# A change to a kernel

A Trainium2 kernel in Tile. Each change is traced through the code before it is run; then its result is given, and at the end why.

## The inputs

From the reference program:

~~~python
D_MODEL = 1024
BATCH = 1
SEQ = 1024
DEPTH = 2
DEC_BATCH = 8
DEC_SEQ = 1
PAST_LEN = 8192
PAGE_SIZE = 128
N_EVEN = (DEPTH + 1) // 2
N_ODD = DEPTH // 2
HGRN_WIDTH = D_MODEL // 2
HGRN_EXPAND = 128
HGRN_HEADS = HGRN_WIDTH // HGRN_EXPAND
HGRN_DK = HGRN_EXPAND
HGRN_DV = HGRN_WIDTH // HGRN_HEADS
HGRN_CHUNK = 64
CONF_WIDTH = D_MODEL - HGRN_WIDTH
CONF_KERNEL = 31
SC_WIDTH = D_MODEL
SC_KERNEL = 3
D_FF = 256 * math.ceil(8 * D_MODEL / 3 / 256)
EVEN_IN = 4 * HGRN_WIDTH + 2 * CONF_WIDTH
ALPHA = (2 * DEPTH) ** 0.25
BETA = (8 * DEPTH) ** -0.25
LN_EPS = 1e-5
RMS_EPS = 1e-6
kernel_name = "hgrn2_conformer_shortconv_hybrid_step"
_drawn_inputs = setup_inputs
def setup_inputs(seed: int = 0) -> dict:
    key = jax.random.key(seed)
    ks = jax.random.split(key, 32)
    nrm = lambda k, shp, s: jax.random.normal(k, shp, jnp.float32) * s
    d = D_MODEL
    even_col_scale = jnp.concatenate([
        jnp.ones((2 * HGRN_WIDTH,)), jnp.full((HGRN_WIDTH,), BETA), jnp.ones((HGRN_WIDTH,)),
        jnp.full((CONF_WIDTH,), BETA), jnp.ones((CONF_WIDTH,))]).astype(jnp.float32)
    sc_col_scale = jnp.concatenate([jnp.ones((2 * SC_WIDTH,)), jnp.full((SC_WIDTH,), BETA)]).astype(jnp.float32)
    return {
        "x_prompt": nrm(ks[0], (BATCH, SEQ, d), 1.0),
        "x_sample": nrm(ks[1], (DEC_BATCH, DEC_SEQ, d), 1.0),
        "state_hgrn": nrm(ks[2], (N_EVEN, DEC_BATCH, HGRN_HEADS, HGRN_DK, HGRN_DV), 0.3),
        "state_conf": nrm(ks[3], (N_EVEN, DEC_BATCH, CONF_KERNEL - 1, CONF_WIDTH), 0.5),
        "state_sconv": nrm(ks[4], (N_ODD, DEC_BATCH, SC_KERNEL - 1, SC_WIDTH), 0.5),
        "w_in_even": nrm(ks[5], (N_EVEN, d, EVEN_IN), d ** -0.5) * even_col_scale,
        "w_out_even": nrm(ks[6], (N_EVEN, HGRN_WIDTH + CONF_WIDTH, d), (HGRN_WIDTH + CONF_WIDTH) ** -0.5 * BETA),
        "hgrn_lb_logits": nrm(ks[7], (N_EVEN, HGRN_WIDTH), 0.1),
        "hgrn_gnorm_w": 1.0 + nrm(ks[8], (N_EVEN, HGRN_DV), 0.05),
        "conf_dw_w": nrm(ks[9], (N_EVEN, CONF_KERNEL, CONF_WIDTH), CONF_KERNEL ** -0.5),
        "conf_dw_b": nrm(ks[10], (N_EVEN, CONF_WIDTH), 0.02),
        "conf_ln_w": 1.0 + nrm(ks[11], (N_EVEN, CONF_WIDTH), 0.05),
        "conf_ln_b": nrm(ks[12], (N_EVEN, CONF_WIDTH), 0.02),
        "sc_w_in": nrm(ks[13], (N_ODD, d, 3 * SC_WIDTH), d ** -0.5) * sc_col_scale,
        "sc_conv_w": nrm(ks[14], (N_ODD, SC_KERNEL, SC_WIDTH), SC_KERNEL ** -0.5),
        "sc_w_out": nrm(ks[15], (N_ODD, SC_WIDTH, d), SC_WIDTH ** -0.5 * BETA),
        "ffn_w1": nrm(ks[16], (DEPTH, d, D_FF), d ** -0.5),
        "ffn_w3": nrm(ks[17], (DEPTH, d, D_FF), d ** -0.5 * BETA),
        "ffn_w2": nrm(ks[18], (DEPTH, D_FF, d), D_FF ** -0.5 * BETA),
        "ln_mix_w": 1.0 + nrm(ks[19], (DEPTH, d), 0.05),
        "ln_mix_b": nrm(ks[20], (DEPTH, d), 0.02),
        "ln_ffn_w": 1.0 + nrm(ks[21], (DEPTH, d), 0.05),
        "ln_ffn_b": nrm(ks[22], (DEPTH, d), 0.02),
    }
def setup_inputs(seed=0):
    import zlib
    import numpy as np
    out = dict(_drawn_inputs(seed))
    spreads = {}
    factors = {'hgrn_gnorm_w': 4.875, 'conf_dw_b': 3.933, 'conf_ln_w': 4.021, 'conf_ln_b': 8.0}
    for name, (base, spread) in spreads.items():
        noise = np.random.default_rng([zlib.crc32(name.encode()), seed]).standard_normal(out[name].shape)
        drawn = base * np.exp(spread * noise) if base else spread * noise
        out[name] = __import__('jax').numpy.asarray(drawn.astype(out[name].dtype))
    for name, factor in factors.items():
        out[name] = (out[name] * factor).astype(out[name].dtype)
    return out
~~~

## The kernel

This version passes the check below.

~~~python
from contextlib import ExitStack
import numpy as np
import concourse.bass as bass
import concourse.tile as tile
from concourse import mybir
from concourse._compat import with_exitstack
F32 = mybir.dt.float32
F32R = mybir.dt.float32r
U8 = mybir.dt.uint8
AF = mybir.ActivationFunctionType
ALU = mybir.AluOpType
PSUM = bass.MemoryType.PSUM
P = 128
D = 1024
SEQ = 1024
NS = 8
T = SEQ + NS
CH = ((0, 384), (384, 768), (768, 1032))
NK = D // P
DFF = 2816
NF = DFF // P
ALPHA = 4.0 ** 0.25
LN_EPS = 1e-5
RMS_EPS = 1e-6
DK = 128
KW = 31
O_BUFS = 8
W_BUFS = 3
SM_BUFS = 3
H_BUFS = 16
SL_BUFS = 6
R_BUFS = 4
WARM = 16
NFIRST = 3
M1 = 2
HD_BUFS = 12
HB_BUFS = 18
HC_BUFS = 24
TP_BUFS = 4
LATER = 1500
DVE_AFFINE = (0,)
DVE_AFFINE_LAST = (5, 6, 7)
SCRIPT = ("S00 C00 X1 C20 S10 C10 S20 G20 C30 S30 X2 C0b S0b G00 G30 G10 L0 Y0 S1b C1b P0 N0 S2b U U U "
          "U C2b S3b D C3b U U U U G01 D G21 G3b G11 L1 G02 G12 G22 R1 L2 Y1 P1 Y2 R2 N1 P2 N2")
NEARLY = 4 * SCRIPT.count("D")
LEVELS = (1, 2, 4, 8, 16, 32, 64)
V_LNMW, V_LNMB, V_LNFW, V_LNFB = 0, 16, 32, 48
V_DWB, V_CLW, V_CLB, V_GN, V_LB, V_SC, V_DW = 64, 68, 72, 76, 77, 81, 105
NV = V_DW + KW * 4
@with_exitstack
def trunk(ctx: ExitStack, tc: tile.TileContext, xT, win0, wout0, win1, wout1, w1, w3, w2, vecs, sh, scf, ssc,
          masks, eye, yT, hp, cp_o, sp_o, hs, cs_o, ss_o):
    nc = tc.nc
    VE, SC, GP, PE = nc.vector, nc.scalar, nc.gpsimd, nc.tensor
    const = ctx.enter_context(tc.tile_pool(name="const", bufs=1))
    big = ctx.enter_context(tc.tile_pool(name="big", bufs=1))
    lnp = ctx.enter_context(tc.tile_pool(name="lnp", bufs=2))
    wsp = ctx.enter_context(tc.tile_pool(name="wsp", bufs=W_BUFS))
    mmp = ctx.enter_context(tc.tile_pool(name="mmp", bufs=8 - SM_BUFS, space=PSUM))
    smp = ctx.enter_context(tc.tile_pool(name="smp", bufs=SM_BUFS, space=PSUM))
    r0, r2 = (big.tile([P, NK, CH[c][1] - CH[c][0]], F32, name=f"r{c}") for c in (0, 2))
    rc = [r0, None, r2]
    ut = r2.rearrange("p k t -> p (k t)")
    hid = []
    X = [[big.tile([P, 4, 384], F32R, name=f"x{c}{n}") for n in ("ha", "hb", "la", "lb")] for c in (0, 1)]
    x2h = big.tile([P, NK, CH[2][1] - CH[2][0]], F32R, name="x2h")
    x2l = big.tile([P, NK, CH[2][1] - CH[2][0]], F32R, name="x2l")
    def xp(k, c):
        if c == 2:
            return x2h[:, k, :], x2l[:, k, :]
        return X[c][k // 4][:, k % 4, :], X[c][2 + k // 4][:, k % 4, :]
    def load_r(c):
        a, b = CH[c]
        if c == 1:
            rc[1] = big.tile([P, NK, 384], F32, name="r1")
        nc.sync.dma_start(rc[c], xT[:, NK * a:NK * b].rearrange("p (k t) -> p k t", k=NK))
    def load_x(c, n):
        a, b = CH[c]
        src = xT[:, NK * a:NK * b].rearrange("p (k t) -> p k t", k=NK)
        for k in range(0, NK, n):
            if c == 0:
                raw = rc[0][:, k:k + n]
            else:
                raw = wsp.tile([P, NK * P], F32, name="raw", bufs=R_BUFS)
                raw = raw[:, :n * (b - a)].rearrange("p (k t) -> p k t", k=n)
            nc.sync.dma_start(raw, src[:, k:k + n, :])
            for j in range(n):
                split(*xp(k + j, c), raw[:, j])
            yield
    def split(hi, lo, src):
        SC.copy(hi, src)
        VE.tensor_tensor(lo, src, hi.bitcast(F32), ALU.subtract)
    wpools = [wsp]
    def unit_tiles():
        pool = wpools.pop(0)
        wpools.append(pool)
        raw = pool.tile([P, NK * P], F32, name="raw", bufs=R_BUFS if pool is wsp else W_BUFS)
        return raw.rearrange("p (k f) -> p k f", f=P), *(pool.tile([P, NK, P], F32R, name=n, bufs=W_BUFS) for n in ("wh", "wl"))
    def load_unit(src, kt, n=NK):
        raw, wh, wl = unit_tiles()
        src = src.rearrange("p (k f) -> p k f", f=P)
        for k in range(0, kt, n):
            e = min(k + n, kt)
            nc.sync.dma_start(raw[:, k:e], src[:, k:e])
            split(wh[:, k:e], wl[:, k:e], raw[:, k:e])
        return wh, wl, kt
    def mm(unit, c, parts=None):
        wh, wl, kt = unit
        ps = mmp.tile([P, 512], F32, name="mm")[:, :CH[c][1] - CH[c][0]]
        for k in range(kt):
            h, l = (parts or xp)(k, c)
            PE.matmul(ps, wl[:, k, :], h, start=k == 0, stop=False)
            PE.matmul(ps, wh[:, k, :], l, start=False, stop=False)
            PE.matmul(ps, wh[:, k, :], h, start=False, stop=k == kt - 1)
        return ps
    on1k = const.tile([P, P], F32, name="on1k")
    VE.memset(on1k, 1.0 / D)
    warm = smp.tile([P, 512], F32, name="sm")
    for _ in range(WARM):
        PE.matmul(warm[:, :P], on1k, on1k, start=True, stop=True)
    first_x = load_x(0, 2)
    next(first_x)
    first_unit = [load_unit(win0[4], NK, 4)]
    for _ in first_x:
        pass
    vec = const.tile([P, NV], F32, name="vec")
    nc.gpsimd.dma_start(vec, vecs)
    ident = const.tile([P, P], F32, name="ident")
    nc.gpsimd.dma_start(ident, eye)
    layer0 = ctx.enter_context(ExitStack())
    own = layer0.enter_context(tc.tile_pool(name="own", bufs=1))
    mk = own.tile([P, 7, 192], U8, name="mk")
    mkd = own.tile([P, 384], U8, name="mkd")
    mraw = big.tile([P, 8, 64], F32, name="mraw", tag="r1")
    nc.gpsimd.dma_start(mraw, masks)
    on512 = own.tile([P, P], F32, name="on512")
    VE.memset(on512, 1.0 / 512)
    ones = const.tile([P, 1], F32, name="ones")
    VE.memset(ones, 1.0)
    mhalf = const.tile([P, 8], F32, name="mhalf")
    VE.memset(mhalf, -0.5)
    GP.tensor_copy(mk.rearrange("p l (c i) -> p l c i", i=64),
                   mraw[:, 0:7, :].unsqueeze(2).broadcast_to([P, 7, 3, 64]))
    GP.tensor_copy(mkd.rearrange("p (c i) -> p c i", i=P), ident.unsqueeze(1).broadcast_to([P, 3, P]))
    lbl = vec[:, V_LB:V_LB + 4]
    lb = const.tile([P, 4], F32, name="lb")
    oml = const.tile([P, 4], F32, name="oml")
    lbt = const.tile([P, 4], F32, name="lbt")
    VE.tensor_tensor(lb, lbl, lbl, ALU.subtract)
    SC.activation(lbt, lb, AF.Exp)
    VE.reciprocal(lb, lbt)
    VE.tensor_tensor(lbt, lb, lbt, ALU.mult)
    VE.tensor_tensor(lb, lbt, lbt, ALU.subtract)
    VE.tensor_scalar(oml, lb, -1.0, 1.0, ALU.mult, ALU.add)
    def col(i):
        return vec[:, i:i + 1]
    def rsqrt_small(dst, src, scale, eps, n, p=P):
        VE.tensor_scalar(dst, src, scale, eps, ALU.mult, ALU.add)
        GP.tensor_tensor(dst, dst, mhalf[:p, :n], ALU.pow)
    steps = []
    def tick():
        if steps and next(steps[0], steps) is steps:
            steps.pop(0)
    def finish():
        while steps:
            tick()
    def begin(g):
        steps.append(g)
        if len(steps) == 1:
            tick()
    def normalise(pairs, w, onesm, denom, last=False):
        acc = lnp.tile([P, 2, 384], F32, name="acc")
        mu = smp.tile([P, 512], F32, name="sm")[:, :w]
        n = len(pairs) - last
        VE.tensor_tensor(acc[:, :, :w], pairs[0], pairs[1], ALU.add)
        for v2 in pairs[2:n]:
            VE.tensor_tensor(acc[:, :, :w], acc[:, :, :w], v2, ALU.add)
        VE.tensor_tensor(acc[:, 0, :w], acc[:, 0, :w], acc[:, 1, :w], ALU.add)
        PE.matmul(mu, onesm, acc[:, 0, :w], start=True, stop=not last)
        if last:
            VE.tensor_tensor(acc[:, 1, :w], pairs[-1][:, 0], pairs[-1][:, 1], ALU.add)
            PE.matmul(mu, onesm, acc[:, 1, :w], start=False, stop=True)
        yield
        nb = 4 if w == 384 else 3
        bw = w // nb
        st = smp.tile([P, 512], F32, name="sm")
        rs = lnp.tile([P, 4], F32, name="rs")
        acc2 = lnp.tile([P, 2, 384], F32, name="acc")
        for j, v2 in enumerate(pairs):
            VE.tensor_tensor(v2, v2, mu.unsqueeze(1).broadcast_to([P, 2, w]), ALU.subtract)
            if j == 0:
                sq = acc2
            elif last and j == 2:
                sq = lnp.tile([P, 2, 384], F32, name="acc")
            else:
                sq = lnp.tile([P, 2, 384], F32, name="sq", bufs=1)
            SC.square(sq[:, :, :w], v2)
            if j and not last:
                VE.tensor_tensor(acc2[:, :, :w], acc2[:, :, :w], sq[:, :, :w], ALU.add)
            if last or j == len(pairs) - 1:
                z = sq if last else acc2
                VE.tensor_tensor(z[:, 0, :w], z[:, 0, :w], z[:, 1, :w], ALU.add)
                for i in range(nb):
                    k = 4 * i + j if last else i
                    PE.matmul(st[:bw, k:k + 1], z[:, 0, i * bw:(i + 1) * bw], ones, start=True, stop=True)
        var = st[:bw, :nb]
        if last:
            var = rs[:bw, :nb]
            VE.tensor_reduce(var, st[:bw, :4 * nb].rearrange("p (i j) -> p i j", j=4), mybir.AxisListType.X, ALU.add)
        rsqrt_small(rs[:bw, :nb], var, 1.0 / denom, LN_EPS, nb, bw)
        yield
        pb = smp.tile([P, 512], F32, name="sm")[:, :w]
        for i in range(nb):
            PE.matmul(pb[:, i * bw:(i + 1) * bw], rs[:bw, i:i + 1].broadcast_to([bw, P]), ident[:bw, :bw],
                      start=True, stop=True)
        for j, v2 in enumerate(pairs):
            VE.tensor_tensor(v2, v2, pb.unsqueeze(1).broadcast_to([P, 2, w]), ALU.mult)
            if j % 2:
                yield
    def layer_norm(c, wi, bi, out=None):
        a, b = CH[c]
        view = rc[c]
        last = out is not None and c == 2
        yield from normalise([view[:, j:j + 2, :] for j in range(0, NK, 2)], b - a, on1k, D, last)
        for k in range(NK):
            v = view[:, k, :]
            if k in (DVE_AFFINE_LAST if last else DVE_AFFINE):
                VE.tensor_scalar(v, v, col(wi + k), col(bi + k), ALU.mult, ALU.add)
            else:
                SC.activation(v, v, AF.Identity, bias=col(bi + k), scale=col(wi + k))
            if out is None:
                split(*xp(k, c), v)
            elif k % 2:
                nc.sync.dma_start(out[:, NK * a:NK * b].rearrange("p (k t) -> p k t", k=NK)[:, k - 1:k + 1, :],
                                  view[:, k - 1:k + 1, :])
            if k % 2:
                yield
    def residual(m, c, ps, first):
        v = rc[c][:, m, :]
        if first:
            VE.scalar_tensor_tensor(v, v, ALPHA, ps, ALU.mult, ALU.add)
        else:
            VE.tensor_tensor(v, v, ps, ALU.add)
    def out_proj(wsrc, chunks):
        for m in range(NK):
            u = load_unit(wsrc[m], NK)
            for c in chunks:
                residual(m, c, mm(u, c), True)
            tick()
    def ffn_up(tile_of, l, m, chunks, put, table=True):
        sl = {}
        u = load_unit(w1[l, m], NK)
        for c in chunks:
            s = tile_of(CH[c][1] - CH[c][0])
            ps = mm(u, c)
            if table:
                SC.activation(s, ps, AF.Silu)
            else:
                SC.activation(s, ps, AF.Sigmoid)
                VE.tensor_tensor(s, ps, s, ALU.mult)
            sl[c] = s
        tick()
        u = load_unit(w3[l, m], NK)
        for c in chunks:
            s = sl[c]
            VE.tensor_tensor(s, mm(u, c), s, ALU.mult)
            split(*put(m, c), s)
        tick()
    def ffn_down(l, ms, chunks, get, first):
        n = len(ms)
        for m in range(NK):
            u = load_unit(w2[l, m][:, ms[0] * P:(ms[0] + n) * P], n)
            for c in chunks:
                ps = mm(u, c, lambda k, c: get(ms[k], c))
                residual(m, c, ps, c in first)
    with tc.tile_pool(name="hg", bufs=1) as hg, tc.tile_pool(name="hg2", bufs=2) as hg2:
        S_end = hg.tile([P, 4, P], F32, name="S_end")
        sc_bufs = [hg.tile([P, 384], F32, name=f"sc{i}") for i in range(2)]
        for t in sc_bufs:
            VE.memset(t, 0.0)
        uhist = hg.tile([P, 4, 30], F32, name="uhist")
        ctile = {}
        uts_used = {1: [], 2: []}
        otile = {}
        def hgrn(h, g, f, q, k, v):
            nch = 2 if g == 2 else 3
            W = nch * P
            sc_buf = sc_bufs[h % 2]
            fp, qp, kp = f[:, :W], q[:, :W], k[:, :W]
            ps = smp.tile([P, 512], F32, name="sm")
            for c in range(nch):
                s = slice(c * P, (c + 1) * P)
                PE.matmul(ps[:, s], kp[:, s], qp[:, s], start=True, stop=True)
            VE.copy_predicated(sc_buf[:, :W], mkd[:, :W], ps[:, :W])
            VE.tensor_tensor(qp, qp, fp, ALU.mult)
            tots = hg.tile([P, 384], F32, name="tots")
            tot, off = fp, 0
            for li, hh in enumerate(LEVELS):
                nb = W // (2 * hh)
                ps = smp.tile([P, 512], F32, name="sm")
                sr = P - hh if hh >= 8 else P
                for c in range(nch):
                    qr = qp[:, c * P:(c + 1) * P].rearrange("p (b two i) -> p b two i", two=2, i=hh)[:, :, 1, :]
                    PE.matmul(ps[:sr, c * 64:(c + 1) * 64].rearrange("p (b i) -> p b i", i=hh),
                              kp[:, c * P:c * P + sr], qr, start=True, stop=True)
                if hh == 64:
                    SC.copy(sc_buf[0:64, :W].rearrange("p (c t) -> p c t", c=nch)[:, :, 64:P],
                            ps[0:64, :W // 2].rearrange("p (c t) -> p c t", c=nch))
                else:
                    dst = sc_buf[:sr, :W].rearrange("p (b two i) -> p b two i", two=2, i=hh)[:, :, 1, :]
                    VE.copy_predicated(dst, mk[:sr, li, :W // 2].rearrange("p (b i) -> p b i", i=hh),
                                       ps[:sr, :W // 2].rearrange("p (b i) -> p b i", i=hh))
                t2 = tot.rearrange("p (b two) -> p b two", two=2)
                q4 = qp.rearrange("p (b two i) -> p b two i", two=2, i=hh)[:, :, 1, :]
                k4 = kp.rearrange("p (b two i) -> p b two i", two=2, i=hh)[:, :, 0, :]
                VE.tensor_tensor(q4, q4, t2[:, :, 0:1].broadcast_to([P, nb, hh]), ALU.mult)
                VE.tensor_tensor(k4, k4, t2[:, :, 1:2].broadcast_to([P, nb, hh]), ALU.mult)
                ntot = tots[:, off:off + nb]
                VE.tensor_tensor(ntot, t2[:, :, 0], t2[:, :, 1], ALU.mult)
                tot, off = ntot, off + nb
            Vt = hg.tile([P, 3, P], F32, name="Vt", bufs=2)
            Kt = hg.tile([P, 3, P], F32, name="Kt", bufs=2)
            for src, dst in ((v, Vt), (kp, Kt)):
                ps = smp.tile([P, 512], F32, name="sm")
                for c in range(nch):
                    PE.transpose(ps[:, c * P:(c + 1) * P], src[:, c * P:(c + 1) * P], ident)
                SC.copy(dst[:, :nch, :], ps[:, :W].rearrange("p (c k) -> p c k", k=P))
            Ss = hg.tile([P, 3, P], F32, name="Ss", bufs=2)
            ps = smp.tile([P, 512], F32, name="sm")
            for c in range(nch):
                PE.matmul(ps[:, c * P:(c + 1) * P], Kt[:, c, :], Vt[:, c, :], start=True, stop=True)
            S_prev = S_end[:, h, :]
            prev = None if g == 0 else S_prev
            for c in range(nch):
                u = ps[:, c * P:(c + 1) * P]
                dst = Ss[:, c, :]
                if prev is None:
                    SC.copy(dst, u)
                else:
                    VE.scalar_tensor_tensor(dst, prev, tot[:, c:c + 1], u, ALU.mult, ALU.add)
                prev = dst
            o = hg.tile([P, 384], F32, name="o", bufs=O_BUFS)
            rs = hg2.tile([P, 6], F32, name="hrs")
            po = smp.tile([P, 512], F32, name="sm")
            for c in range(nch):
                s = slice(c * P, (c + 1) * P)
                S0 = Ss[:, c - 1, :] if c else (None if g == 0 else S_prev)
                PE.matmul(po[:, s], sc_buf[:, s], Vt[:, c, :], start=True, stop=S0 is None)
                if S0 is not None:
                    PE.matmul(po[:, s], qp[:, s], S0, start=False, stop=True)
                osq = hg2.tile([P, P], F32, name="osq")
                SC.activation(osq, po[:, s], AF.Square, accum_out=rs[:, c:c + 1])
            SC.copy(o[:, :W], po[:, :W])
            rsqrt_small(rs[:, :nch], rs[:, :nch], 1.0 / P, RMS_EPS, nch)
            for c in range(nch):
                s = slice(c * P, (c + 1) * P)
                SC.activation(o[:, s], o[:, s], AF.Copy, scale=rs[:, c:c + 1])
            SC.copy(S_prev, Ss[:, nch - 1, :])
            if g == 2:
                nc.sync.dma_start(hp[h], S_prev)
                fs, qs, ks, vs = (z[:, W:W + NS] for z in (f, q, k, v))
                ps = smp.tile([P, 512], F32, name="sm")
                PE.transpose(ps[:NS, 0:P], vs, ident)
                PE.transpose(ps[:NS, P:2 * P], ks, ident)
                kv = hg.tile([NS, 2, P], F32, name="kv")
                SC.copy(kv, ps[:NS, 0:2 * P].rearrange("p (a k) -> p a k", k=P))
                po = smp.tile([P, 512], F32, name="sm")
                osm = o[:, W:W + NS]
                for b0 in range(0, NS, 4):
                    bs = slice(b0, b0 + 4)
                    vm = hg.tile([NS, 4, P], F32, name="vm")
                    S0t = hg.tile([P, 4, P], F32, name="S0t")
                    nc.sync.dma_start(S0t, sh[h][:, bs])
                    VE.tensor_tensor(vm, kv[:, 0:1, :].broadcast_to([NS, 4, P]),
                                     ident[:NS, bs].unsqueeze(2).broadcast_to([NS, 4, P]), ALU.mult)
                    for b in range(4):
                        SC.activation(S0t[:, b], S0t[:, b], AF.Copy, scale=fs[:, b0 + b:b0 + b + 1])
                    ps = smp.tile([P, 512], F32, name="sm")
                    pv = ps.rearrange("p (b v) -> p b v", v=P)
                    PE.matmul(pv, kv[:, 1, :], vm, start=True, stop=True)
                    VE.tensor_tensor(S0t, S0t, pv, ALU.add)
                    nc.sync.dma_start(hs[h][:, bs], S0t)
                    for b in range(4):
                        PE.matmul(po[:, b0 + b:b0 + b + 1], S0t[:, b, :], qs[:, b0 + b:b0 + b + 1], start=True, stop=True)
                SC.copy(osm, po[:, :NS])
                ssq = hg.tile([P, NS], F32, name="ssq")
                SC.square(ssq, po[:, :NS])
                st = smp.tile([P, 512], F32, name="sm")
                PE.matmul(st[:NS, 8:9], ssq, ones, start=True, stop=True)
                rsqrt_small(rs[:NS, 5:6], st[:NS, 8:9], 1.0 / P, RMS_EPS, 1, NS)
                PE.matmul(st[:, 16:16 + NS], rs[:NS, 5:6].broadcast_to([NS, P]), ident[:NS, :NS], start=True, stop=True)
                VE.tensor_tensor(osm, osm, st[:, 16:16 + NS], ALU.mult)
            otile[h, g] = o
        def head_units(h, gs):
            tiles = {g: [hg2.tile([P, 384], F32, name=n) for n in ("f", "q", "k", "v")] for g in gs}
            u = first_unit.pop() if first_unit else load_unit(win0[4 + h], NK)
            for g in gs:
                w = CH[g][1] - CH[g][0]
                f, k = tiles[g][0][:, :w], tiles[g][2][:, :w]
                ps = mm(u, g)
                SC.activation(f, ps, AF.Sigmoid)
                SC.activation(k, ps, AF.Sigmoid, scale=-1.0)
                SC.activation(f, f, AF.Identity, bias=lb[:, h:h + 1], scale=oml[:, h:h + 1])
                SC.activation(k, k, AF.Copy, scale=oml[:, h:h + 1])
            u = load_unit(win0[h], NK)
            for g in gs:
                q = tiles[g][1][:, :CH[g][1] - CH[g][0]]
                ps = mm(u, g)
                SC.activation(q, ps, AF.Sigmoid)
                VE.scalar_tensor_tensor(q, ps, DK ** -0.5, q, ALU.mult, ALU.mult)
            u = load_unit(win0[8 + h], NK)
            for g in gs:
                SC.copy(tiles[g][3][:, :CH[g][1] - CH[g][0]], mm(u, g))
            return tiles
        def put_y(k, c, y):
            split(*xp(k, c), y)
        def gate_units(h, gs):
            u = load_unit(win0[12 + h], NK)
            for g in gs:
                w = CH[g][1] - CH[g][0]
                ps = mm(u, g)
                gt = hg2.tile([P, 384], F32, name="ct")[:, :w]
                SC.activation(gt, ps, AF.Sigmoid)
                VE.scalar_tensor_tensor(gt, ps, col(V_GN), gt, ALU.mult, ALU.mult)
                o = otile[h, g]
                W = 256 if g == 2 else 384
                pt = smp.tile([P, 512], F32, name="sm")
                for c in range(0, W, P):
                    PE.transpose(pt[:, c:c + P], o[:, c:c + P], ident)
                VE.tensor_tensor(o[:, :W], pt[:, :W], gt[:, :W], ALU.mult)
                if g == 2:
                    VE.tensor_tensor(o[:, W:w], o[:, W:w], gt[:, W:w], ALU.mult)
        def conv(i, gs, u, acc):
            w = sum(CH[g][1] - CH[g][0] for g in gs)
            W = w - NS if 2 in gs else w
            VE.tensor_scalar(acc[:, :w], u[:, 30:30 + w], col(V_DW + 30 * 4 + i), col(V_DWB + i), ALU.mult, ALU.add)
            for d in range(1, KW):
                lo = d if gs[0] == 0 else 0
                VE.scalar_tensor_tensor(acc[:, lo:W], u[:, 30 + lo - d:30 + W - d], col(V_DW + (30 - d) * 4 + i),
                                        acc[:, lo:W], ALU.mult, ALU.add)
            if 2 in gs:
                st = hg.tile([P, NS, 30], F32, name="stc", tag="vm")
                nc.sync.dma_start(st, scf[i])
                nw = hg.tile([P, NS, 30], F32, name="ncs", tag="S0t")
                SC.copy(nw[:, :, 0:29], st[:, :, 1:30])
                SC.copy(nw[:, :, 29], u[:, 30 + W:30 + W + NS])
                nc.sync.dma_start(cs_o[i], nw)
                nc.sync.dma_start(cp_o[i], u[:, W:W + 30])
                dw = vec[:, V_DW:V_DW + 120].rearrange("p (j i) -> p i j", i=4)[:, i, :]
                VE.tensor_tensor(st, st, dw.unsqueeze(1).broadcast_to([P, NS, 30]), ALU.mult)
                ts = hg.tile([P, NS], F32, name="tcs")
                VE.tensor_reduce(ts, st, mybir.AxisListType.X, ALU.add)
                VE.tensor_tensor(acc[:, W:W + NS], acc[:, W:W + NS], ts, ALU.add)
        def conv_units(i, gs):
            off, w = {}, 0
            for g in gs:
                off[g] = 30 + w
                w += CH[g][1] - CH[g][0]
            if (gs, i // 2) not in ctile:
                t = hg.tile([P, 2, w], F32, name=f"cc{len(gs)}", bufs=2)
                ctile[gs, i // 2] = t
                for g in gs:
                    ctile[g, i // 2] = t[:, :, off[g] - 30:off[g] - 30 + CH[g][1] - CH[g][0]]
            n = 2112 // (30 + w)
            j = (30 + w) * (len(uts_used[len(gs)]) % n)
            uts_used[len(gs)].append(j)
            u_t = ut[:, j:j + 30 + w]
            parts = {g: u_t[:, off[g]:off[g] + CH[g][1] - CH[g][0]] for g in gs}
            u = load_unit(win0[20 + i], NK)
            for g in gs:
                SC.activation(parts[g], mm(u, g), AF.Sigmoid)
            u = load_unit(win0[16 + i], NK)
            for g in gs:
                VE.tensor_tensor(parts[g], mm(u, g), parts[g], ALU.mult)
            if gs[0]:
                SC.copy(u_t[:, 0:30], uhist[:, i, :])
            else:
                SC.copy(uhist[:, i, :], u_t[:, 384:414])
            p = tc.cur_priority
            tc.cur_priority = p + LATER
            conv(i, gs, u_t, ctile[gs, i // 2][:, i % 2, :])
            tc.cur_priority = p
        def conv_finish(g):
            w = CH[g][1] - CH[g][0]
            pairs = [ctile[g, j] for j in range(2)]
            yield from normalise(pairs, w, on512, 512)
            for i in range(4):
                v = pairs[i // 2][:, i % 2, :]
                sg = hg2.tile([P, 384], F32, name="ct")[:, :w]
                SC.activation(sg, v, AF.Sigmoid, bias=col(V_CLB + i), scale=col(V_CLW + i))
                SC.activation(v, v, AF.Identity, bias=col(V_CLB + i), scale=col(V_CLW + i))
                VE.tensor_tensor(v, v, sg, ALU.mult)
                put_y(4 + i, g, v)
                if i % 2:
                    yield
        def part(m, c):
            j = m % 4
            if not hid:
                hid.append(big.tile([P, 8, 384], F32R, name="hid", tag="r1"))
            return hid[0][:, j, :], hid[0][:, 4 + j, :]
        def rest_of_x(c):
            for _ in load_x(c, 2):
                pass
        def ct_tile(w):
            return hg2.tile([P, 384], F32, name="ct")[:, :w]
        early = 0
        for token in SCRIPT.split():
            op, gs = token[0], {"b": (1, 2)}.get(token[-1]) or (int("0" + token[1:][-1:]),)
            g, i = gs[0], int("0" + token[1:-1])
            if op == "S":
                tiles = head_units(i, gs)
                for g in gs:
                    hgrn(i, g, *tiles[g])
            elif op == "C":
                conv_units(i, gs)
            elif op == "G":
                gate_units(i, gs)
            elif op == "L":
                for _ in conv_finish(g):
                    pass
            elif op == "Y":
                for h in range(4):
                    put_y(h, g, otile[h, g][:, :CH[g][1] - CH[g][0]])
            elif op == "X":
                rest_of_x(g)
            elif op == "R":
                load_r(g)
            elif op == "P":
                out_proj(wout0, gs)
            elif op == "N":
                for _ in layer_norm(g, V_LNMW, V_LNMB):
                    pass
            elif op == "U":
                ffn_up(ct_tile, 0, early, (0,), part, False)
                early += 1
            elif op == "D":
                ffn_down(0, list(range(early - 4, early)), (0,), part, (0,) if early == 4 else ())
    layer0.close()
    ALL = (0, 1, 2)
    (X0HA, X0HB, X0LA, X0LB), (X1HA, X1HB, X1LA, X1LB) = X
    def project(pair, T, uv, out, done):
        raws = []
        for w in (*pair, None, None):
            r = wsp.tile([P, NK * P], F32, name="raw", bufs=R_BUFS).rearrange("p (k f) -> p k f", f=P)
            if w is not None:
                nc.sync.dma_start(r, w.rearrange("p (k f) -> p k f", f=P))
            raws.append(r)
        a, b, sa, sb = raws
        lo, hi = slice(0, 4), slice(4, 8)
        def parts(r, n=NK):
            wh = wsp.tile([P, NK, P], F32R, name="wh")
            wl = wsp.tile([P, NK, P], F32R, name="wl")
            split(wh[:, :n], wl[:, :n], r)
            return [(wh[:, s], wl[:, s]) for s in (lo, hi)]
        def product(w, t):
            ps = mmp.tile([P, 512], F32, name="mm")[:, :384]
            for k in range(4):
                PE.matmul(ps, w[1][:, k], t[0][:, k], start=k == 0, stop=False)
                PE.matmul(ps, w[0][:, k], t[1][:, k], start=False, stop=False)
                PE.matmul(ps, w[0][:, k], t[0][:, k], start=False, stop=k == 3)
            return ps
        def put(i, c, x, y, op):
            o = out(i, c)
            VE.tensor_tensor(o, x, y, op)
            done(i, c, o)
        A11, A12 = parts(a)
        u, v = uv
        p1 = product(A11, (X0HA, X0LA))
        SC.copy(u, p1)
        p2 = product(A12, (X0HB, X0LB))
        put(0, 0, u, p2, ALU.add)
        VE.tensor_tensor(sa[:, hi], a[:, lo], b[:, lo], ALU.add)
        VE.tensor_tensor(sa[:, lo], sa[:, hi], b[:, hi], ALU.add)
        S2, S3 = parts(sa)
        p6 = product(S2, T[2])
        VE.tensor_tensor(u, u, p6, ALU.add)
        p7 = product(S3, T[3])
        VE.tensor_tensor(v, p7, u, ALU.subtract)
        VE.tensor_tensor(sb[:, lo], sa[:, lo], a[:, hi], ALU.add)
        VE.tensor_tensor(sb[:, hi], b[:, lo], b[:, hi], ALU.add)
        S4, S1 = parts(sb)
        p3 = product(S4, (X1HB, X1LB))
        VE.tensor_tensor(u, u, p3, ALU.add)
        p5 = product(S1, (X1HA, X1LA))
        put(1, 1, v, p5, ALU.subtract)
        put(0, 1, u, p5, ALU.add)
        A22, _ = parts(b[:, hi], 4)
        p4 = product(A22, T[4])
        put(1, 0, v, p4, ALU.add)
    def add(tile, hi, lo):
        VE.tensor_tensor(tile, hi.bitcast(F32), lo.bitcast(F32), ALU.add)
    def t2_t3(T):
        for k in (slice(0, 2), slice(2, 4)):
            a, b = (lnp.tile([P, 2, 384], F32, name="acc") for _ in "ab")
            c = lnp.tile([P, 2, 384], F32, name="sq", bufs=1)
            add(a, X1HA[:, k], X1LA[:, k])
            add(b, X1HB[:, k], X1LB[:, k])
            VE.tensor_tensor(c, a, b, ALU.subtract)
            split(T[3][0][:, k], T[3][1][:, k], c)
            c = lnp.tile([P, 2, 384], F32, name="sq", bufs=1)
            add(c, X0HA[:, k], X0LA[:, k])
            VE.tensor_tensor(c, c, a, ALU.subtract)
            VE.scalar_tensor_tensor(b, c, -1.0, b, ALU.mult, ALU.subtract)
            split(T[2][0][:, k], T[2][1][:, k], b)
    def t1_t4(T):
        for k in (slice(0, 2), slice(2, 4)):
            a, b = (lnp.tile([P, 2, 384], F32, name="acc") for _ in "ab")
            c = lnp.tile([P, 2, 384], F32, name="sq", bufs=1)
            add(a, X1HA[:, k], X1LA[:, k])
            add(b, X0HA[:, k], X0LA[:, k])
            VE.tensor_tensor(a, b, a, ALU.subtract)
            split(X1HA[:, k], X1LA[:, k], a)
            add(b, X1HB[:, k], X1LB[:, k])
            VE.scalar_tensor_tensor(b, a, -1.0, b, ALU.mult, ALU.subtract)
            add(c, X0HB[:, k], X0LB[:, k])
            VE.tensor_tensor(c, c, b, ALU.add)
            split(T[4][0][:, k], T[4][1][:, k], c)
    class Swiglu:
        def __init__(self, l):
            self.l, self.parts = l, {}
        def up(self, ms, chunks):
            for m in ms:
                ffn_up(self.tmp, self.l, m, chunks, self.put)
        def norm(self, c, out=None):
            begin(layer_norm(c, V_LNFW + 8 * self.l, V_LNFB + 8 * self.l, out))
        def down(self, ms, chunks, first=()):
            n = len(ms)
            q = NK // n
            for m0 in range(0, NK, q):
                raw, wh, wl = unit_tiles()
                src = w2[self.l, m0:m0 + q][:, :, ms[0] * P:(ms[0] + n) * P].rearrange("q p f -> p q f")
                nc.sync.dma_start(raw.rearrange("p (q n) f -> p q (n f)", q=q), src)
                split(wh, wl, raw)
                for j in range(q):
                    u = wh[:, j * n:(j + 1) * n], wl[:, j * n:(j + 1) * n], n
                    for c in chunks:
                        residual(m0 + j, c, mm(u, c, lambda k, c: self.parts[ms[k], c]), c in first)
                tick()
        def head_pool(self, act):
            def put(m, c):
                t = act.tile([P, 2, 384], F32R, name="hd", bufs=HD_BUFS)[:, :, :CH[c][1] - CH[c][0]]
                self.parts[m, c] = t[:, 0], t[:, 1]
                return self.parts[m, c]
            self.put = put
            self.tmp = lambda w: act.tile([P, 386], F32, name="sl", bufs=SL_BUFS)[:, :w]
        def main_pool(self, act):
            def put(m, c):
                self.parts[m, c] = [act.tile([P, 384], F32R, name="hb", bufs=HB_BUFS)[:, :CH[c][1] - CH[c][0]]
                                    for _ in "hl"]
                return self.parts[m, c]
            self.put = put
            self.tmp = lambda w: act.tile([P, 384], F32, name="hb", bufs=HB_BUFS)[:, :w]
            self.short = lambda: act.tile([P, 384], F32, name="tp", bufs=TP_BUFS)
        def up_g(self, m):
            s = {(i, c): self.tmp(384) for i in (0, 1) for c in (0, 1)}
            def step(w, out, done):
                project((w[self.l, m], w[self.l, m + 1]), self.T, (self.short(), self.short()), out, done)
            step(w1, lambda i, c: s[i, c], lambda i, c, p: SC.activation(s[i, c], p, AF.Silu))
            yield
            def gate(i, c, p):
                VE.tensor_tensor(s[i, c], p, s[i, c], ALU.mult)
                split(*self.put(m + i, c), s[i, c])
            step(w3, lambda i, c: self.short(), gate)
            yield
        def main_g(self, first):
            before = None
            for m in range(first, NF, 2):
                steps = self.up_g(m)
                next(steps)
                if before is not None:
                    self.down((before, before + 1), (0, 1))
                next(steps)
                before = m
            self.down((before, before + 1), (0, 1))
        def tail(self, act, first, out):
            def put(m, c):
                self.parts[m, c] = [act.tile([P, 264], F32R, name="hb", bufs=HC_BUFS) for _ in "hl"]
                return self.parts[m, c]
            self.put = put
            self.tmp = lambda w: act.tile([P, 264], F32, name="hb", bufs=HC_BUFS)
            wpools.append(act)
            for m in range(first, NF, 4):
                ms = list(range(m, min(m + 4, NF)))
                self.up(ms, (2,))
                self.down(ms, (2,))
                if m == first:
                    self.norm(0, out)
                    self.norm(1, out)
            wpools.remove(act)
            finish()
            self.norm(2, out)
            if out is not None:
                finish()
    def t_pair(pool, j):
        return [pool.tile([P, 4, 384], F32R, name=f"t{j}{n}") for n in "hl"]
    F0 = Swiglu(0)
    with tc.tile_pool(name="t0", bufs=1, reuse_waits="tile") as tp:
        F0.T = {j: t_pair(tp, j) for j in (2, 3)}
        with tc.tile_pool(name="head0", bufs=1, reuse_waits="tile") as act:
            F0.head_pool(act)
            ms = list(range(NEARLY, NEARLY + 4))
            for c in ALL:
                F0.up(ms[:NFIRST], (c,))
            F0.up(ms[NFIRST:], ALL)
            F0.down(ms, ALL, (1, 2))
            for m in range(0, NEARLY, 4):
                ms = list(range(m, m + 4))
                F0.up(ms, (1, 2))
                if m == 0:
                    t2_t3(F0.T)
                p = tc.cur_priority
                F0.down(ms, (1, 2))
        with tc.tile_pool(name="main0", bufs=1, reuse_waits="tile") as act:
            F0.T[4] = t_pair(act, 4)
            F0.main_pool(act)
            q = tc.cur_priority
            tc.cur_priority = p
            t1_t4(F0.T)
            tc.cur_priority = q
            F0.main_g(NEARLY + 4)
    with tc.tile_pool(name="tail0", bufs=1, reuse_waits="tile") as act:
        F0.tail(act, NEARLY + 4, None)
    with tc.tile_pool(name="mix", bufs=1, reuse_waits="tile") as act:
        T = {j: t_pair(act, j) for j in (2, 3, 4)}
        stt = act.tile([P, NK, 2, NS], F32, name="stt")
        nc.sync.dma_start(stt, ssc)
        nws = act.tile([P, NK, 2, NS], F32, name="nws")
        SC.copy(nws[:, :, 0, :], stt[:, :, 1, :])
        nwp = act.tile([P, NK, 2], F32, name="nwp")
        zhist = act.tile([P, NK, 2], F32, name="zhist")
        zs = {(i, c): act.tile([P, 2 + CH[c][1] - CH[c][0]], F32, name=f"z{i}{c}") for c in ALL for i in range(NK)}
        def ends(i, c):
            z = zs[i, c]
            if c:
                SC.copy(z[:, 0:2], zhist[:, i, :])
            if c < 2:
                SC.copy(zhist[:, i, :], z[:, 384:386])
        def taps(i, c, y):
            w0, w1_, w2_ = (col(V_SC + 8 * j + i) for j in range(3))
            z = zs[i, c]
            w = CH[c][1] - CH[c][0]
            e = w - NS if c == 2 else w
            VE.tensor_scalar(y, z[:, 2:2 + w], w2_, None, ALU.mult)
            for d, wd in ((1, w1_), (2, w0)):
                lo = d if c == 0 else 0
                VE.scalar_tensor_tensor(y[:, lo:e], z[:, 2 + lo - d:2 + e - d], wd, y[:, lo:e], ALU.mult, ALU.add)
            if c == 2:
                s = y[:, e:w]
                VE.scalar_tensor_tensor(s, stt[:, i, 1, :], w1_, s, ALU.mult, ALU.add)
                VE.scalar_tensor_tensor(s, stt[:, i, 0, :], w0, s, ALU.mult, ALU.add)
                SC.copy(nws[:, i, 1, :], z[:, 2 + e:2 + w])
                SC.copy(nwp[:, i, :], z[:, e:2 + e])
        def two(name, bufs):
            t = lnp.tile([P, 2, 384], F32, name=name, bufs=bufs)
            return t[:, 0], t[:, 1]
        def mix1(i, chunks):
            u = load_unit(win1[8 + i], NK)
            for c in chunks:
                SC.copy(zs[i, c][:, 2:], mm(u, c))
            tick()
            u = load_unit(win1[16 + i], NK)
            ys = {}
            for c in chunks:
                z = zs[i, c]
                VE.tensor_tensor(z[:, 2:], mm(u, c), z[:, 2:], ALU.mult)
                ends(i, c)
                ys[c] = two("acc", 2)[0][:, :CH[c][1] - CH[c][0]]
                taps(i, c, ys[c])
            tick()
            u = load_unit(win1[i], NK)
            for c in chunks:
                VE.tensor_tensor(zs[i, c][:, 2:], mm(u, c), ys[c], ALU.mult)
            tick()
        def mix_g(i):
            def z(m, c):
                return zs[i + m, c][:, 2:]
            project((win1[8 + i], win1[9 + i]), T, two("acc", 2), z, lambda m, c, p: None)
            def gate(m, c, p):
                VE.tensor_tensor(z(m, c), p, z(m, c), ALU.mult)
            project((win1[16 + i], win1[17 + i]), T, two("acc", 2), lambda m, c: two("sq", 1)[0], gate)
            for m in (0, 1):
                for c in (0, 1):
                    ends(i + m, c)
            def last(m, c, p):
                taps(i + m, c, last.y)
                VE.tensor_tensor(z(m, c), p, last.y, ALU.mult)
            def out(m, c):
                o, last.y = two("sq", 1)
                return o
            project((win1[i], win1[1 + i]), T, two("acc", 2), out, last)
        def parts_of(c):
            for k in range(NK):
                split(*xp(k, c), zs[k, c][:, 2:])
        mix1(0, (0, 1))
        t2_t3(T)
        mix1(1, (0, 1))
        finish()
        t1_t4(T)
        for i in range(0, NK, 2):
            if i:
                mix_g(i)
            for j in (i, i + 1):
                mix1(j, (2,))
            if i == NK - 2:
                for c in ALL:
                    parts_of(c)
        nc.sync.dma_start(ss_o, nws)
        nc.sync.dma_start(sp_o, nwp)
    F1 = Swiglu(1)
    with tc.tile_pool(name="t1", bufs=1, reuse_waits="tile") as tp:
        F1.T = {j: t_pair(tp, j) for j in (2, 3)}
        with tc.tile_pool(name="head1", bufs=1, reuse_waits="tile") as act:
            F1.head_pool(act)
            ms = list(range(4))
            for c in ALL:
                out_proj(wout1, (c,))
                finish()
                begin(layer_norm(c, V_LNMW + 8, V_LNMB + 8))
                if c:
                    F1.up(ms[:NFIRST], (c - 1,))
            finish()
            F1.up(ms[:NFIRST], (2,))
            F1.up(ms[NFIRST:], ALL)
            t2_t3(F1.T)
            p = tc.cur_priority
            F1.down(ms, ALL, ALL)
        with tc.tile_pool(name="main1", bufs=1, reuse_waits="tile") as act:
            F1.T[4] = t_pair(act, 4)
            F1.main_pool(act)
            q = tc.cur_priority
            tc.cur_priority = p
            t1_t4(F1.T)
            tc.cur_priority = q
            F1.main_g(4)
    with tc.tile_pool(name="tail1", bufs=1, reuse_waits="tile") as act:
        F1.tail(act, 4, yT)
def _masks():
    m = np.zeros((P, 8, 64), np.float32)
    s = np.arange(P)
    for li, h in enumerate(LEVELS):
        t = np.arange(P).reshape(-1, 2, h)[:, 1, :].reshape(-1)
        ok = (s[:, None] // (2 * h) == t[None, :] // (2 * h)) & (s[:, None] % (2 * h) < h)
        m[:, li, :] = ok
    return m
def _units(w):
    K, N = w.shape
    return np.ascontiguousarray(w.reshape(K // P, P, N // P, P).transpose(2, 1, 0, 3)).reshape(N // P, P, K)
def _cols(v):
    return v.reshape(-1, P).T
def kernel(**inputs):
    import concourse.bacc as bacc
    from concourse.bass_utils import run_bass_kernel_spmd
    I = {k: np.asarray(v) for k, v in inputs.items()}
    x = np.concatenate([I["x_prompt"][0], I["x_sample"][:, 0]], axis=0)
    vecs = np.concatenate([_cols(I[n]) for n in (
        "ln_mix_w", "ln_mix_b", "ln_ffn_w", "ln_ffn_b", "conf_dw_b", "conf_ln_w", "conf_ln_b", "hgrn_gnorm_w",
        "hgrn_lb_logits", "sc_conv_w", "conf_dw_w")], axis=1)
    arrays = {
        "xT": np.concatenate([x[a:b].T.reshape(NK, P, b - a).transpose(1, 0, 2).reshape(P, -1) for a, b in CH], axis=1),
        "win0": _units(I["w_in_even"][0]), "wout0": _units(I["w_out_even"][0]),
        "win1": _units(I["sc_w_in"][0]), "wout1": _units(I["sc_w_out"][0]),
        "w1": np.stack([_units(w) for w in I["ffn_w1"]]), "w3": np.stack([_units(w) for w in I["ffn_w3"]]),
        "w2": np.stack([_units(w) for w in I["ffn_w2"]]),
        "vecs": vecs,
        "sh": I["state_hgrn"][0].transpose(1, 2, 0, 3),
        "scf": I["state_conf"][0].reshape(NS, 30, 4, P).transpose(2, 3, 0, 1),
        "ssc": I["state_sconv"][0].reshape(NS, 2, NK, P).transpose(3, 2, 1, 0),
        "masks": _masks(), "eye": np.eye(P, dtype=np.float32),
    }
    outs = {"yT": (P, NK * T), "hp": (4, P, P), "cp": (4, P, 30), "sp": (P, NK, 2), "hs": (4, P, NS, P),
            "cs": (4, P, NS, 30), "ss": (P, NK, 2, NS)}
    nc = bacc.Bacc("TRN2", target_bir_lowering=False, num_devices=1, dynamic_dma_scratch_size=4096)
    feeds, args = {}, []
    for n, a in arrays.items():
        a = np.ascontiguousarray(a)
        feeds["in_" + n] = a
        args.append(nc.dram_tensor("in_" + n, a.shape, mybir.dt.from_np(a.dtype), kind="ExternalInput").ap())
    for n, s in outs.items():
        args.append(nc.dram_tensor("out_" + n, s, F32, kind="ExternalOutput").ap())
    with tile.TileContext(nc) as tc:
        trunk(tc, *args)
    res = run_bass_kernel_spmd(nc, [feeds], core_ids=[0]).results[0]
    g = {n: np.asarray(res["out_" + n]) for n in outs}
    y = np.concatenate([g["yT"][:, NK * a:NK * b].reshape(P, NK, b - a).transpose(1, 0, 2).reshape(D, b - a)
                        for a, b in CH], axis=1)
    return (
        np.ascontiguousarray(y[:, :SEQ].T)[None],
        np.ascontiguousarray(y[:, SEQ:].T)[:, None],
        g["hp"][None, None],
        np.ascontiguousarray(g["cp"].reshape(512, 30).T)[None, None],
        np.ascontiguousarray(g["sp"].transpose(2, 1, 0).reshape(2, D))[None, None],
        np.ascontiguousarray(g["hs"].transpose(2, 0, 1, 3))[None],
        np.ascontiguousarray(g["cs"].transpose(2, 3, 0, 1).reshape(NS, 30, 512))[None],
        np.ascontiguousarray(g["ss"].transpose(3, 2, 1, 0).reshape(NS, 2, D))[None],
    )
~~~

## The check

Each version is built for the chip and then run in the instruction-level simulator with its race detector on. The run must end, and the outputs must be finite and agree with the reference within bounds. A version can fail by a data race, a semaphore race, a deadlock, NaN or inf, wrong values, a read of memory that it has not written, or a refusal by the build. The simulator fills memory that was never written with NaN and refuses most reads of bytes that still belong to an earlier tile. Tile gives a tile its slot at its first write; tiles of one tag take their slots in the order in which the code first writes them, while other ready work may be reordered; a deadlock over slots is found when the kernel is built.

## Change 1, to the kernel above

~~~diff
--- before.py
+++ after.py
@@ -753,18 +753,20 @@
         def two(name, bufs):
             t = lnp.tile([P, 2, 384], F32, name=name, bufs=bufs)
             return t[:, 0], t[:, 1]
-        def mix1(i, chunks):
+        def z_of(i, chunks):
             u = load_unit(win1[8 + i], NK)
             for c in chunks:
                 SC.copy(zs[i, c][:, 2:], mm(u, c))
             tick()
             u = load_unit(win1[16 + i], NK)
-            ys = {}
             for c in chunks:
                 z = zs[i, c]
                 VE.tensor_tensor(z[:, 2:], mm(u, c), z[:, 2:], ALU.mult)
+        def y_of(i, chunks):
+            ys = {}
+            for c in chunks:
                 ends(i, c)
-                ys[c] = two("acc", 2)[0][:, :CH[c][1] - CH[c][0]]
+                ys[c] = act.tile([P, 264], F32, name="y2") if c == 2 else two("acc", 2)[0]
                 taps(i, c, ys[c])
             tick()
             u = load_unit(win1[i], NK)
@@ -781,6 +783,10 @@
             for m in (0, 1):
                 for c in (0, 1):
                     ends(i + m, c)
+            for j in (i, i + 1):
+                y_of(j, (2,))
+            if i == NK - 2:
+                parts_of(2)
             def last(m, c, p):
                 taps(i + m, c, last.y)
                 VE.tensor_tensor(z(m, c), p, last.y, ALU.mult)
@@ -791,19 +797,40 @@
         def parts_of(c):
             for k in range(NK):
                 split(*xp(k, c), zs[k, c][:, 2:])
-        mix1(0, (0, 1))
-        t2_t3(T)
-        mix1(1, (0, 1))
+        def t_steps():
+            for k in (0, 2):
+                (B11, B21), (B12, B22) = ((rc[c][:, k:k + 2], rc[c][:, 4 + k:6 + k]) for c in (0, 1))
+                ks = slice(k, k + 2)
+                a, b = (lnp.tile([P, 2, 384], F32, name="acc") for _ in "ab")
+                VE.tensor_tensor(a, B12, B22, ALU.subtract)
+                split(T[3][0][:, ks], T[3][1][:, ks], a)
+                yield
+                VE.tensor_tensor(b, B11, B12, ALU.subtract)
+                split(X1HA[:, ks], X1LA[:, ks], b)
+                yield
+                a = lnp.tile([P, 2, 384], F32, name="sq", bufs=1)
+                VE.scalar_tensor_tensor(a, b, -1.0, B22, ALU.mult, ALU.subtract)
+                split(T[2][0][:, ks], T[2][1][:, ks], a)
+                yield
+                b = lnp.tile([P, 2, 384], F32, name="acc")
+                VE.tensor_tensor(b, B21, a, ALU.add)
+                split(T[4][0][:, ks], T[4][1][:, ks], b)
+                yield
+        for i in (0, 1):
+            z_of(i, (0, 1))
+            y_of(i, (0, 1))
         finish()
-        t1_t4(T)
-        for i in range(0, NK, 2):
-            if i:
-                mix_g(i)
-            for j in (i, i + 1):
-                mix1(j, (2,))
-            if i == NK - 2:
-                for c in ALL:
-                    parts_of(c)
+        begin(t_steps())
+        for i in range(NK):
+            z_of(i, (2,))
+            tick()
+            if i < 2:
+                y_of(i, (2,))
+        finish()
+        for i in range(2, NK, 2):
+            mix_g(i)
+        parts_of(0)
+        parts_of(1)
         nc.sync.dma_start(ss_o, nws)
         nc.sync.dma_start(sp_o, nwp)
     F1 = Swiglu(1)
@@ -812,14 +839,14 @@
         with tc.tile_pool(name="head1", bufs=1, reuse_waits="tile") as act:
             F1.head_pool(act)
             ms = list(range(4))
-            for c in ALL:
+            for c in (2, 0, 1):
                 out_proj(wout1, (c,))
                 finish()
                 begin(layer_norm(c, V_LNMW + 8, V_LNMB + 8))
-                if c:
-                    F1.up(ms[:NFIRST], (c - 1,))
+            F1.up(ms[:NFIRST], (2,))
+            F1.up(ms[:NFIRST], (0,))
             finish()
-            F1.up(ms[:NFIRST], (2,))
+            F1.up(ms[:NFIRST], (1,))
             F1.up(ms[NFIRST:], ALL)
             t2_t3(F1.T)
             p = tc.cur_priority
~~~

### Trace

1. The hunks in order.
   - `mix1` splits into `z_of` (units `win1[8+i]`, `win1[16+i]`) and `y_of` (`ends`, `taps`, unit `win1[i]`). Chunk 2's `ys` moves from lnp tag "acc" to a new tag "y2" in `act`, `[P, 264]` F32.
   - `mix_g` gains `y_of(j, (2,))` for two columns before the third `project`, and `parts_of(2)` at `i == 6`.
   - `t_steps`, a generator, replaces `t2_t3(T)` and `t1_t4(T)` in the mix phase. It reads `rc[0]`, `rc[1]` and writes `T[2..4]`, X1HA and X1LA.
   - The driver loop is reordered: `z_of(i, (2,))` for all eight i first, and `y_of(i, (2,))` there only for i < 2.
   - In head1, `out_proj` runs chunks (2, 0, 1); the `F1.up` calls move.

2. Space for "y2". The resident pools per partition are:
   - const: 512 + 928 + 512 + 5·32 = 2112.
   - big: r0 12288, r2 8448, eight X tiles 49152, x2h and x2l 16896, tag r1 12288; total 99072.
   - lnp: 2·3072 + 3072 + 2·32 = 9280.
   - wsp: raw 4·4096, wh and wl 6·4096; total 40960.

   These sum to 151424. The mix pool had T at 36864, stt and nws 1024, nwp and zhist 128, sixteen z tiles of 1544 padded to 1568 = 25088, and eight of 1064 padded to 1088 = 8704; total 71808. The new tile adds 1056, giving 72864, and a total of 224288. The Trainium skill's SBUF page gives 224 KiB active less the descriptor scratch; with `dynamic_dma_scratch_size=4096` that is 229376 − 4096 = 225280. The tile fits with less than 1,000 bytes left. The margin is thin, but the sum is below the limit.

3. Does `t_steps` compute the same values? `layer_norm` writes `v = view[:, k, :]` in place and then `split(*xp(k, c), v)`, so rc[0] and rc[1] hold x. In `tail`, `norm(0)` and `norm(1)` are followed by `finish()`, so both are final before the mix. With k = 0: B11 = rc[0][0:2], B21 = rc[0][4:6], B12 and B22 likewise from rc[1].
   - T3 = B12 − B22, as the old `c = a − b`.
   - X1HA gets B11 − B12, as the old `b − a` in `t1_t4`.
   - T2 = −b − B22 = B12 − B11 − B22, matching the old expression.
   - T4 = B21 + T2, matching.

   k = 2 covers rows 2:4 and 6:8. All operands are [P, 2, 384] in SBUF on VE, with at most two tensor inputs. The values agree up to rounding of hi + lo.

4. Is anything still reading original X1HA when `t_steps` overwrites it? `y_of(1, (0, 1))` runs its matmuls over `xp(k, 1)` and precedes `begin(t_steps())`. Afterwards, until the second `finish()`, only `z_of(i, (2,))` and `y_of(0/1, (2,))` are issued, which read x2h and x2l. Tile orders the write after the earlier reads. `mix_g` then uses X1HA as T1, as `project` expects, after `finish()` has drained all the yields. `begin` runs one tick, with the step list empty from the preceding `finish()`.

5. Slots of "acc" and "sq". In `t_steps` each trip first-writes a (acc), b (acc), a (sq), then a third acc. The third acc takes the first a's slot, whose readers are all in its own `split`. No other acc is requested in that stretch, since chunk 2 uses y2. Earlier, could `y_of(0, (0, 1))` holding two acc tiles across `tick()` deadlock with the chunk 2 norm? The norm's acc was requested at `begin`; its acc2 comes in the tick inside `z_of(0)`, before ys. The tick inside `y_of(0)` runs the `pb` stage, which requests no acc. The consuming `VE.tensor_tensor(zs[i, c][:, 2:], mm(u, c), ys[c], ...)` depends on chunks 0 and 1 only. The slots recycle.

6. "y2" has one slot. Each `y_of(j, (2,))` writes it in `taps` and consumes it in its own last product. The next call waits for that reader, and nothing before the reader needs the next call. For c = 2 the tile is 264 wide, and `zs[i, 2][:, 2:]` is 264 wide. `taps` writes `y[:, 0:264]` entirely in its first `tensor_scalar`, so no unwritten byte is read.

7. History columns. `ends(i, 2)` reads `zhist[:, i, :]`, written by `ends(i, 1)` from `z[:, 384:386]`. For i = 0, 1, `y_of(i, (0, 1))` runs earlier. For i = 2 (and 4, 6), `mix_g` runs `ends(i + m, c)` over c in (0, 1) before `y_of`. In `y_of`, `ends(i, 0)` then `ends(i, 1)` keep the order: zs[i,1][:,0:2] is filled before its own taps. Chunk 0 never reads columns 0:2, because `lo = d`. Early `z_of` for i up to 7 writes separate tiles `z{i}2`, with columns 2: unchanged until that i's `y_of`. In `taps`, `nws` and `nwp` copy z before the product overwrites it. All eight i reach `taps` for chunk 2, so `ss_o` and `sp_o` are complete.

8. `parts_of(2)` at i = 6 overwrites x2h and x2l. Are any chunk 2 matmuls on the old x still to come? `z_of(0..7, (2,))` is issued before any `mix_g`; `y_of` for 0, 1 in the loop, 2..5 in earlier `mix_g` calls, 6 and 7 just above. None remain. `project` reads X0, X1 and T only. `parts_of(0)` and `parts_of(1)` come after the last `mix_g`, so X0 and X1 are free to change there too. `parts_of` is defined before the first call, and closure `act` is still the mix pool.

9. The taps in the third project read zs of chunks 0 and 1, untouched by the chunk 2 work. Its `two("sq", 1)` requests follow the gate's, with no holder left open by `y_of`.

10. Head1. Chunk 2: `out_proj`, `finish()`, begin LN(2). Chunk 0: `out_proj`'s ticks complete LN(2), so `finish()` finds nothing left, begin LN(0). Chunk 1: likewise completes LN(0), begins LN(1). `F1.up(.., (2,))` needs LN(2), done; `(0,)` needs LN(0), done; the ticks of these two calls complete LN(1) before `(1,)`. LN's split into xp(k, c) comes after the `out_proj` reads of the same chunk. Tag "hd": 3·3 + 3 = 12 puts against 12 slots, all consumed by `down`, so the order of chunks does not matter. `t2_t3(F1.T)` follows every LN.

11. Weighing. No faulty read or order was found. The riskiest new access is the overwrite of X1HA in `t_steps` while other units are in progress; it is closed by those units being chunk 2 only. The other exposure is the margin of less than 1,000 bytes, which rests on the sum in step 2. The forecast is that the build succeeds and the outputs agree.

Verdict before the run: it passes the check (chance of passing: 87 in 100).

### Result

The version passed the check. It also gave the right result on a Trainium2 chip.

## Why change 1 passed

A near version read memory that it had not written, or went out of bounds:

~~~text
RuntimeError: Attempt to read data for sbuf tensor zhist_12299 (id: 1231) accessed memory that's potentially conflicting with
  - wh_12079 (line 98, id: 1202)
~~~

From that version to this one:

~~~diff
--- before.py
+++ after.py
@@ -754,5 +754,5 @@
             t = lnp.tile([P, 2, 384], F32, name=name, bufs=bufs)
             return t[:, 0], t[:, 1]
-        def mix1(i, chunks):
+        def z_of(i, chunks):
             u = load_unit(win1[8 + i], NK)
             for c in chunks:
@@ -760,10 +760,12 @@
             tick()
             u = load_unit(win1[16 + i], NK)
-            ys = {}
             for c in chunks:
                 z = zs[i, c]
                 VE.tensor_tensor(z[:, 2:], mm(u, c), z[:, 2:], ALU.mult)
+        def y_of(i, chunks):
+            ys = {}
+            for c in chunks:
                 ends(i, c)
-                ys[c] = two("acc", 2)[0][:, :CH[c][1] - CH[c][0]]
+                ys[c] = act.tile([P, 264], F32, name="y2") if c == 2 else two("acc", 2)[0]
                 taps(i, c, ys[c])
             tick()
@@ -782,4 +784,8 @@
                 for c in (0, 1):
                     ends(i + m, c)
+            for j in (i, i + 1):
+                y_of(j, (2,))
+            if i == NK - 2:
+                parts_of(2)
             def last(m, c, p):
                 taps(i + m, c, last.y)
@@ -811,12 +817,15 @@
                 split(T[4][0][:, ks], T[4][1][:, ks], b)
                 yield
-        mix1(0, (0, 1))
-        mix1(1, (0, 1))
+        for i in (0, 1):
+            z_of(i, (0, 1))
+            y_of(i, (0, 1))
         finish()
         begin(t_steps())
         for i in range(NK):
-            mix1(i, (2,))
+            z_of(i, (2,))
+            tick()
+            if i < 2:
+                y_of(i, (2,))
         finish()
-        parts_of(2)
         for i in range(2, NK, 2):
             mix_g(i)
~~~

The weakest point is `zhist`. `ends(i, 2)` runs `SC.copy(z[:, 0:2], zhist[:, i, :])`, and the only writers of that column are `ends(i, 0)` and then `ends(i, 1)`, with `SC.copy(zhist[:, i, :], z[:, 384:386])`; chunk 2 needs the value from `ends(i, 1)`. Columns 0 and 1 are written by the first loop, but columns 2 to 7 only inside `mix_g`, through `ends(i + m, c)` over `c in (0, 1)`.

The near version looped `mix1(i, (2,))` over all eight `i` before any `mix_g`. At i = 2 the copy therefore read a `zhist` column that no one had written. The message names the read of `zhist_12299` and the conflicting `wh_12079`, likely a weight tile of the closed `tail0` pool, whose bytes `zhist` had taken over.

This version runs only `z_of(i, (2,))` early, which touches columns `2:` of each z tile. `y_of`, which contains `ends` and `taps`, runs early only under `if i < 2`; for the others `y_of(j, (2,))` stands in `mix_g` after the `ends` loop. `parts_of(2)` moves with it, after the last unit that reads old chunk 2 data.

The rule, from the check and the message, is that most reads of bytes that still belong to an earlier tile, because the new tile has not written them, are refused, as the copy from `zhist` was. In the kernel before the change, `mix_g(i)` preceded `mix1(j, (2,))` for i ≥ 2.

The trace in hindsight. Step 7 decided it: it placed the writer of each `zhist` column before its chunk 2 reader, i = 0 and 1 through the first loop and i = 2, 4, 6 through the `ends` loop in `mix_g`. Step 8 covered the moved `parts_of(2)`. The recount of step 2 gives 224288 against 225280, so less than 1,000 bytes remain, and the build settles that the new tile fits. Step 11 named the overwrite of X1HA as riskiest, while the near version broke at `zhist`, which step 7 had closed. The passing result settles the doubts about "acc" slots and rounding.

To carry over. When a function is split so that part of it runs earlier for all iterations, list each small history tile it reads, and check for every index that its writer still comes first, not only for the first indices.
